# A change to a kernel

A Trainium2 kernel in raw Bass. Each change is traced through the code before it is run; then its result is given, and at the end why.

## The inputs

From the reference program:

~~~python
D_MODEL = 1024
BATCH = 1
SEQ = 1024
DEPTH = 1
MEM_LEN = 256
ROPE_THETA = 10000.0
MAX_POS_OFFSET = 1024
RET_HEADS = 4
RET_DK = 64
RET_DV = 64
RET_CHUNK = 128
RET_W = RET_HEADS * RET_DV
SGU_GROUPS = 4
SGU_DIM = 64
SGU_CHUNK = 128
SGU_W = SGU_GROUPS * SGU_DIM
MLA_HEADS = 8
MLA_Q_RANK = 256
MLA_KV_RANK = 128
MLA_NOPE = 64
MLA_ROPE = 32
MLA_V = 64
MLA_W = MLA_HEADS * MLA_V
ATTN_BLOCK = 128
D_MIX = RET_W + SGU_W + MLA_W
IN_COLS = 4 * RET_W + 2 * SGU_W + MLA_Q_RANK + MLA_KV_RANK + MLA_ROPE
XA_HEADS = 4
XA_DIM = 128
XA_W = XA_HEADS * XA_DIM
N_EXPERTS = 16
N_GROUPS = 4
EXPERTS_PER_GROUP = N_EXPERTS // N_GROUPS
TOP_K = 2
D_EXPERT = 256
DEEPNORM_ALPHA = (2 * DEPTH) ** 0.25
DEEPNORM_BETA = (8 * DEPTH) ** -0.25
LN_EPS = 1e-5
kernel_name = 'hybrid_retention_sgu_mla_moe'
~~~

The reference program's inputs, by name, type and shape:

~~~text
x: float32 [1, 1024, 1024]
mem: float32 [1, 256, 1024]
positions: int32 [1, 1024]
w_in: float32 [1, 1024, 1952]
w_out: float32 [1, 1024, 1024]
sgu_ln_g: float32 [1, 256]
sgu_ln_b: float32 [1, 256]
sgu_w: float32 [1, 4, 128, 128]
sgu_b: float32 [1, 4, 128]
mla_q_norm_g: float32 [1, 256]
mla_w_uq: float32 [1, 256, 768]
mla_kv_norm_g: float32 [1, 128]
mla_w_ukv: float32 [1, 128, 1024]
xa_wq: float32 [1, 1024, 512]
xa_wk: float32 [1, 1024, 512]
xa_wv: float32 [1, 1024, 512]
xa_wo: float32 [1, 512, 1024]
ln_mix_g: float32 [1, 1024]
ln_mix_b: float32 [1, 1024]
ln_xa_g: float32 [1, 1024]
ln_xa_b: float32 [1, 1024]
ln_moe_g: float32 [1, 1024]
ln_moe_b: float32 [1, 1024]
router_w: float32 [1024, 16]
router_bias: float32 [16]
expert_w_gate: float32 [1, 16, 1024, 256]
expert_w_up: float32 [1, 16, 1024, 256]
expert_w_down: float32 [1, 16, 256, 1024]
~~~

## The kernel

This version passes the check below. Parts that the changes do not touch are left out, as marked.

~~~python
import math
import concourse.bass as bass
import numpy as np
from concourse import mybir
f32 = mybir.dt.float32
f32r = mybir.dt.float32r
i32 = mybir.dt.int32
bf16 = mybir.dt.bfloat16
ACT = mybir.ActivationFunctionType
ALU = mybir.AluOpType
AX = mybir.AxisListType
P = 128
# ... lines 13 to 16 left out
RH, RD = 4, 64
# ... lines 18 to 27 left out
CAP = 176
SLOTS = NE * CAP
NOWHERE = 65535
ROW = D + NE + 4
# ... lines 32 to 47 left out
def constants():
# ... lines 49 to 53 left out
    for h in range(RH):
# ... lines 55 to 58 left out
        rows = slice(RD * (h % 2), RD * (h % 2) + RD)
        c[rows, C_QDEC + P * (h // 2):C_QDEC + P * (h // 2) + P] = np.exp(lg[h] * (r + 1))[None, :]
        c[rows, C_ST + h // 2] = np.exp(lg[h] * P)
# ... lines 62 to 69 left out
    def at(name, kib, shape, dt=f32):
        return nc.alloc_sbuf_tensor_at(name, shape, dt, offset=SBUF_BASE + int(kib * 1024))
# ... lines 72 to 74 left out
def project(nc, k):
    at, A = k.at, k.dram
# ... lines 77 to 101 left out
    EARLY, LATE = slice(0, HALF), slice(HALF, S)
# ... lines 103 to 119 left out
    with nc.psum_tensor("unit_ps", [P, 4, 512], f32) as ps, \
# ... lines 121 to 167 left out
        def _(act):
            def split_w(c, s):
# ... lines 170 to 173 left out
                act.activation(whi[:, s, 0:w], wraw[:, s, 0:w], ACT.Copy).then_inc(w_hi_done, 1)
            def split_late(s):
                act.wait_ge(x_late_loaded[s % RAWX], 16 * (s // RAWX + 1))
                act.activation(xhi[:, s, LATE], xraw[:, s % RAWX, LATE], ACT.Copy).then_inc(x_late_hi_done, 1)
            for s in range(KD):
                act.wait_ge(x_loaded[s % RAWX], 16 * (s // RAWX + 1))
                act.activation(xhi[:, s, EARLY], xraw[:, s % RAWX, EARLY], ACT.Copy).then_inc(x_hi_done, 1)
# ... lines 181 to 190 left out
            for u, (c, t) in enumerate(units):
# ... lines 192 to 194 left out
                if c == CH_VG:
                    act.activation(k.rv[:, t, :], ps[:, b, 0:RW], ACT.Copy).then_inc(act_part, 1)
# ... lines 197 to 199 left out
                elif c == CH_UV:
                    act.activation(k.su[:, t, :], ps[:, b, 0:SW], ACT.Copy).then_inc(act_part, 1)
# ... lines 202 to 208 left out
        def _(pe):
            def part(u, s):
# ... lines 211 to 216 left out
                hi, lo = xhi[:, s, t * P:(t + 1) * P], xlo[:, s, t * P:(t + 1) * P]
                o = ps[:, b, 0:w]
                pe.matmul(o, hi, whi[:, s, 0:w], start=(s == 0), stop=False)
                pe.matmul(o, hi, wlo[:, s, 0:w], start=False, stop=False)
                last = pe.matmul(o, lo, whi[:, s, 0:w], start=False, stop=(s == KD - 1))
# ... lines 222 to 234 left out
        def _(dve):
# ... lines 236 to 240 left out
            def split_w(c, s):
# ... lines 242 to 244 left out
                dve.tensor_tensor(wlo[:, s, 0:w], wraw[:, s, 0:w], whi[:, s, 0:w].bitcast(f32), ALU.subtract)\
                   .then_inc(w_lo_done, 1)
            def reduce_angles(s):
# ... lines 248 to 256 left out
                elif s == 3:
                    link(dve.tensor_scalar(turns[:], ang[:], 1.0 / (2 * math.pi), magic, ALU.mult, ALU.add))
                    link(dve.tensor_scalar(turns[:], turns[:], magic, None, ALU.subtract))
# ... lines 260 to 275 left out
            def split_late(s):
                dve.wait_ge(x_late_hi_done, s + 1)
                dve.tensor_tensor(xlo[:, s, LATE], xraw[:, s % RAWX, LATE], xhi[:, s, LATE].bitcast(f32), ALU.subtract)\
                   .then_inc(x_late_lo_done, 1)
            for s in range(KD):
                dve.wait_ge(x_hi_done, s + 1)
                dve.tensor_tensor(xlo[:, s, EARLY], xraw[:, s % RAWX, EARLY], xhi[:, s, EARLY].bitcast(f32), ALU.subtract)\
# ... lines 283 to 291 left out
            for u, (c, t) in enumerate(units):
# ... lines 293 to 302 left out
                if c == CH_QK:
# ... lines 304 to 310 left out
                    dve.tensor_tensor(o4[:, :, 0, :], a4[:, :, 0, :], b4[:, :, 1, :], ALU.subtract)
                    link(dve.tensor_tensor(o4[:, :, 1, :], b4[:, :, 0, :], a4[:, :, 1, :], ALU.add))
                elif c == CH_LAT:
# ... lines 314 to 317 left out
                    dve.tensor_tensor(k.kr[:, t, 0:16], ta[:, 0:16], tb[:, 16:32], ALU.subtract)
# ... lines 319 to 323 left out
                elif c == CH_UV:
# ... lines 325 to 328 left out
                    dve.tensor_scalar(ta[:, 0:SW], ps[:, b, SW:2 * SW], mv[:, 0:1], rs[:, 0:1], ALU.subtract, ALU.mult)\
# ... lines 330 to 357 left out
def prepare(nc, k):
    at, A, cst = k.at, k.dram, k.cst
# ... lines 360 to 374 left out
    on = at("ret_on", 99, [P, RH, RD])
# ... lines 376 to 404 left out
    with nc.psum_tensor("banks2", [P, 8, 512], f32) as ps, \
# ... lines 406 to 415 left out
        def _(pe):
# ... lines 417 to 431 left out
            for t in range(NT):
# ... lines 433 to 444 left out
                for h in (0, 2, 1, 3):
                    r = slice(RD * (h % 2), RD * (h % 2) + RD)
# ... lines 447 to 488 left out
        def _(act):
            def copy_latents(t):
                act.wait_ge(lat_t, t + 1)
                act.activation(lat[:, t % 2, :], ps[:, 0, 0:QR + KVR], ACT.Copy).then_inc(lat_copied, 1)
# ... lines 493 to 495 left out
                act.activation(qkt[:, t % 2, :], ps[:, 1, :], ACT.Copy).then_inc(qk_copied, 1)
            copy_latents(0)
            for t in range(NT):
                tok = slice(t * P, (t + 1) * P)
                act.wait_ge(v_sum, t + 1)
                act.activation(k.v[:, t, :], ps[:, 2, :], ACT.Copy).then_inc(v_copied, 1)
                act.wait_ge(q_sum, t + 1)
                act.activation(qtok[:, t % 2, :, 0:NOPE].rearrange("p (j h) d -> p j h d", j=2),
                               ps[:, 3:5, 0:HD].rearrange("p j (h d) -> p j h d", d=MQ)[:, :, :, 0:NOPE], ACT.Copy)\
# ... lines 505 to 508 left out
                for j in range(2):
                    act.activation(k.kT[0:NOPE, j:MH:2, tok],
                                   ps[NOPE * j:NOPE * (j + 1), 5, :].rearrange("p (h t) -> p h t", t=P), ACT.Copy)\
                       .then_inc(kn_copied, 1)
                act.wait_ge(q_t, t + 1)
                for j in range(2 if t + 1 < NT else 1):
                    act.activation(k.qT[0:MQ, t, 4 * j:4 * j + 4, :],
                                   ps[0:MQ, 3 + j, :].rearrange("p (h t) -> p h t", t=P), ACT.Copy, scale=MLA_SCALE)\
                       .then_inc(qT_copied, 1)
        @block.vector
        def _(dve):
# ... lines 520 to 525 left out
            for t in range(NT):
                b = t % 2
                tok = slice(t * P, (t + 1) * P)
# ... lines 529 to 550 left out
                dve.tensor_tensor(qtok[:, b, :, NOPE:NOPE + 16], ta[:, :, 0:16], tb[:, :, 16:32], ALU.subtract)
# ... lines 552 to 562 left out
                if t + 1 < NT:
                    dve.wait_ge(kv_sum, t + 1)
                    for h in range(RH):
                        r = slice(RD * (h % 2), RD * (h % 2) + RD)
# ... lines 567 to 571 left out
                    for h in range(RH):
                        last = dve.tensor_scalar(on[:, h, :], ps[:, 7, h * RD:(h + 1) * RD], mv4[:, h, 0:1], rs4[:, h:h + 1],
                                                 ALU.subtract, ALU.mult)
# ... lines 575 to 601 left out
def mix_out(nc, k, sps, others, done):
    at, A, cst = k.at, k.dram, k.cst
# ... lines 604 to 630 left out
    class Mix:
# ... lines 632 to 668 left out
        def tensor(pe):
# ... lines 670 to 675 left out
            for t in range(NT):
# ... lines 677 to 685 left out
                for s in range(KD):
                    if t == 0:
                        pe.wait_ge(w_lo, s + 1)
                    hi, lo = mhi[:, t % 2, s, :], mlo[:, t % 2, s, :]
                    for j in range(2):
                        o, c = acc[(t + 1) % 2][:, j, :], slice(512 * j, 512 * j + 512)
                        pe.matmul(o, hi, whi[:, s, c], start=(s == 0), stop=False)
                        pe.matmul(o, hi, wlo[:, s, c], start=False, stop=False)
                        last = pe.matmul(o, lo, whi[:, s, c], start=False, stop=(s == KD - 1))
                last.then_inc(summed, 1)
        @staticmethod
        def split_high(act, s):
# ... lines 698 to 700 left out
            act.activation(whi[:, s, :], wraw[:, s, :], ACT.Copy).then_inc(w_hi, 1)
        @staticmethod
        def scalar(act):
            for t in range(NT):
# ... lines 705 to 709 left out
                act.activation(mhi[:, t % 2].rearrange("p s c -> p (s c)"), tps[:, t % 2].rearrange("p j c -> p (j c)"), ACT.Copy)\
# ... lines 711 to 720 left out
        def split_low(dve, s):
            dve.wait_ge(w_hi, s + 1)
            dve.tensor_tensor(wlo[:, s, :], wraw[:, s, :], whi[:, s, :].bitcast(f32), ALU.subtract).then_inc(w_lo, 1)
        @staticmethod
        def rest(dve, t):
            dve.wait_ge(m_hi, t + 1)
            dve.tensor_tensor(mlo[:, t % 2].rearrange("p s c -> p (s c)"), tps[:, t % 2].rearrange("p j c -> p (j c)"),
                              mhi[:, t % 2].rearrange("p s c -> p (s c)").bitcast(f32), ALU.subtract).then_inc(m_lo, 1)
        @staticmethod
        def vector(dve):
# ... lines 731 to 735 left out
            def norm(t):
                dve.wait_ge(rstd_ready, t + 1)
                link(dve.scalar_tensor_tensor(tmp[:], x1[:, t, 0:D], mv[:, t % 2, 0:1], g[:], ALU.subtract, ALU.mult))
# ... lines 739 to 772 left out
def attend(nc, k):
    at, A, cst = k.at, k.dram, k.cst
# ... lines 775 to 800 left out
        k.sem(n) for n in ("k_hi_made", "q_hi_made", "q_lo_made", "k_lo_made", "k_old_lo_made"))
    on, mv4, rs4, ret_ps = k.ret_last
    nc.clear_and_free_semaphores([s for s in k.used[:older] if s is not k.ret_rstd_ready and s is not k.early_loaded])
    with nc.psum_tensor("s_ps", [P, 2, 2, 512], f32) as sps, \
            nc.psum_tensor("t_ps", [P, 2, 512], f32) as tps, \
            nc.psum_tensor("o_ps", [P, 2, 512], f32) as ops, \
# ... lines 807 to 829 left out
        def _(pe):
            def scores(u):
# ... lines 832 to 841 left out
                for j, (h, a, z) in enumerate(parts(u)):
                    out, keys = sps[:, u % 2, j, 0:(z - a) * P], slice(a * P, z * P)
# ... lines 844 to 899 left out
        def _(act):
            def keys_high(t):
# ... lines 902 to 904 left out
                tok = slice(t * P, (t + 1) * P)
                act.activation(k_hi[0:MQ, :, tok], k.kT[0:MQ, :, tok], ACT.Copy).then_inc(k_hi_made, 1)
            def queries_high(t):
                if t - 2 >= SPLIT:
                    act.wait_ge(scored, units.index((t - 1, 0)))
                act.activation(q_hi[0:MQ, t % 2], k.qT[0:MQ, t], ACT.Copy).then_inc(q_hi_made, 1)
            early = {3: 0, 4: 1, 5: 2, 7: SPLIT}
            for u in range(len(units) + 1):
# ... lines 913 to 928 left out
                if u >= 1:
# ... lines 930 to 934 left out
                    act.activation(probT[:, v % 2, 1, 0:(z - a) * P], tps[:, 1, 0:(z - a) * P], ACT.Copy).then_inc(pT_copied_act, 1)
                if u < KEYS_EARLY:
                    act.wait_ge(keys_sum, u + 1)
                    act.activation(k.xkT[:, u, :], sps[:, 1 - u, 0, 0:MEM], ACT.Copy).then_inc(keys_taken, 1)
# ... lines 939 to 949 left out
        def _(dve):
# ... lines 951 to 961 left out
            def end_retention():
                dve.wait_ge(k.ret_rstd_ready, NT)
                for h in range(RH):
                    last = dve.tensor_scalar(on[:, h, :], ret_ps[:, 7, h * RD:(h + 1) * RD], mv4[:, h, 0:1], rs4[:, h:h + 1],
                                             ALU.subtract, ALU.mult)
# ... lines 967 to 1002 left out
        def _(pool):
            def keys_low(t):
                pool.wait_ge(k_hi_made, t + 1)
                tok = slice(t * P, (t + 1) * P)
                pool.tensor_tensor(k_lo[0:MQ, :, tok], k.kT[0:MQ, :, tok], k_hi[0:MQ, :, tok].bitcast(f32), ALU.subtract)\
                    .then_inc(k_lo_made, 1)
            def queries_low(t):
                pool.wait_ge(q_hi_made, t - SPLIT + 1)
                pool.tensor_tensor(q_lo[0:MQ, t], k.qT[0:MQ, t], q_hi[0:MQ, t % 2].bitcast(f32), ALU.subtract)\
# ... lines 1012 to 1014 left out
            for h in range(0, MH, 2):
                pool.wait_ge(scored, units.index((SPLIT - 1, h)) + 1)
                heads, tok = slice(h, h + 2), slice(0, SPLIT * P)
                pool.tensor_tensor(k_lo[0:MQ, heads, tok], k.kT[0:MQ, heads, tok], k_hi[0:MQ, heads, tok].bitcast(f32), ALU.subtract)\
# ... lines 1019 to 1027 left out
def cross_attend(nc, k):
    at, A, cst = k.at, k.dram, k.cst
# ... lines 1030 to 1080 left out
    in_first = at("in_first_expert", 73, [P, NT, CAP])
    first_ids = at("first_expert_ids", 202.5, [P, CAP])
# ... lines 1083 to 1097 left out
    flat = "p j c -> p (j c)"
    BATCHES = [(0, 4), (4, 6), (6, 8)]
    with nc.psum_tensor("x_tps", [P, 2, 512], f32) as tps, nc.psum_tensor("x_qps", [P, 512], f32) as qps, \
            nc.psum_tensor("x_sps", [P, 2, 512], f32) as sps, nc.psum_tensor("x_ops", [P, 512], f32) as ops, \
            nc.psum_tensor("x_acc", [P, 2, 512], f32) as acc, nc.Block(no_gpsimd_drain=True) as block:
        place_ps = [sps[:, 0, 0:4 * NE], qps[:, 128:128 + 2 * NE], qps[:, 192:192 + 2 * NE]]
        first_ps = [sps[:, 0, 0:2 * CAP], sps[:, 1, 0:2 * CAP], ops[:, 0:2 * CAP], acc[:, 0, 0:2 * CAP]]
        @block.sync
        def _(sp):
            sp.wait_ge(q_lo, KD)
            for s in range(XH):
                sp.dma_start(rawo[:, s, :], A["xa_wo"][s * P:(s + 1) * P, :]).then_inc(o_loaded, 16)
            sp.dma_start(rw[:], A["router_w"].rearrange("(s p) e -> p s e", p=P)).then_inc(rw_loaded, 16)
            sp.dma_start(rb[:], over(A["router_bias"], [P, NE])).then_inc(loaded, 16)
            sp.wait_ge(v_sum, 2)
            sp.dma_start(g[:], over(A["ln_xa_g"], [P, D])).then_inc(loaded, 16)
            sp.dma_start(b[:], over(A["ln_xa_b"], [P, D])).then_inc(loaded, 16)
            sp.wait_ge(w_lo, XH)
            sp.dma_start(k.e_dn[:], A["w_dn"][0].rearrange("s p n -> p s n")).then_inc(k.dn_loaded, 16)
            sp.dma_start(k.g3[:], over(A["ln_moe_g"], [P, D])).then_inc(k.gains_loaded, 16)
            sp.dma_start(k.b3[:], over(A["ln_moe_b"], [P, D])).then_inc(k.gains_loaded, 16)
            sp.wait_ge(q_sum, NT)
            for e in range(2):
                sp.dma_start(k.e_gu[:, e], A["w_gu"][e].rearrange("s p n -> p s n")).then_inc(k.gu_loaded[e], 16)
        @block.tensor
        def _(pe):
            def turn(t):
                if t >= 2:
                    pe.wait_ge(pT_taken, t - 1)
                if t >= 4:
                    pe.wait_ge(x2_copied, t - 3)
                if t == NT - 1:
                    pe.wait_ge(mix_normed, 1)
                for j in range(KD):
                    last = pe.transpose(tps[:, j // 4, (j % 4) * P:(j % 4 + 1) * P], x1[:, t, j * P:(j + 1) * P], ident)
                last.then_inc(x_t, 1)
            def queries(t, parts):
# ... lines 1135 to 1198 left out
            def place(n):
                lo, hi = BATCHES[n]
# ... lines 1201 to 1207 left out
                last = pe.matmul(o, tri[:], sel_b[:, lo:hi, :].rearrange("p t e -> p (t e)"), start=True, stop=(hi == 1))
                for t in range(hi - 1):
                    first = max(t + 1, lo)
                    last = pe.matmul(o[:, NE * (first - lo):NE * (hi - lo)], ones[:],
                                     over(sel_b[:, t:t + 1, :], [P, hi - first, NE]), start=False, stop=(t == hi - 2))
                last.then_inc(placed, 1)
            def outputs(t):
# ... lines 1215 to 1220 left out
                for s in range(XH):
                    for j in range(2):
                        o, c = acc[:, j, :], slice(512 * j, 512 * j + 512)
# ... lines 1224 to 1227 left out
            def first_rows(t, chunks):
                pe.wait_ge(first_made, t + 1)
                for s in chunks:
# ... lines 1231 to 1234 left out
                    last = pe.matmul(first_ps[s // 2][:, (s % 2) * CAP:(s % 2 + 1) * CAP], x1[:, t, s * P:(s + 1) * P], in_first[:, t, :],
# ... lines 1236 to 1297 left out
        def _(act):
            def x_high(t):
# ... lines 1300 to 1302 left out
                act.activation(xhi[:].rearrange(flat), tps[:].rearrange(flat), ACT.Copy).then_inc(x_hi, 1)
            def copy_x2(t):
# ... lines 1305 to 1307 left out
                act.activation(x2T[:].rearrange("p s c -> p (s c)"), tps[:].rearrange(flat), ACT.Copy).then_inc(x2_copied, 1)
# ... lines 1309 to 1313 left out
            for s in range(KD):
                act.activation(k.wq_hi[:, s, :], k.wq_raw[:, s, :], ACT.Copy).then_inc(q_hi, 1)
            for t in range(NT + 1):
                if t:
# ... lines 1318 to 1320 left out
                    act.activation(probT[:].rearrange(flat), tps[:].rearrange(flat), ACT.Copy).then_inc(pT_taken, 1)
                if t < NT:
                    act.wait_ge(q_sum, t + 1)
                    act.activation(qtok[:], qps[:], ACT.Copy, scale=XA_SCALE).then_inc(q_taken, 1)
                if t:
# ... lines 1326 to 1328 left out
                    act.activation(ohi[:].rearrange(flat), ops[:], ACT.Copy).then_inc(o_hi, 1)
                if t < NT:
                    act.wait_ge(q_t, t + 1)
                    act.activation(qT[:].rearrange(flat), qps[:], ACT.Copy).then_inc(qT_taken, 1)
# ... lines 1333 to 1345 left out
                if t == 0:
                    for s in range(XH):
                        act.wait_ge(o_loaded, 16 * XH)
                        act.activation(k.xwo_hi[:, s, :], rawo[:, s, :], ACT.Copy).then_inc(w_hi, 1)
# ... lines 1350 to 1352 left out
            for c in range(4):
                act.wait_ge(first_sum, c + 1)
                act.activation(k.xgT[:, 2 * c:2 * c + 2, :], first_ps[c].rearrange("p (s c) -> p s c", c=CAP), ACT.Copy).then_inc(k.xgT_made, 1)
        @block.vector
        def _(dve):
# ... lines 1358 to 1362 left out
            def x_rest(t):
                dve.wait_ge(x_hi, t + 1)
                dve.tensor_tensor(xlo[:].rearrange(flat), tps[:].rearrange(flat), xhi[:].rearrange(flat).bitcast(f32), ALU.subtract)\
# ... lines 1366 to 1374 left out
            def norm(t):
# ... lines 1376 to 1378 left out
                link(dve.scalar_tensor_tensor(tmp[:], x1[:, t, 0:D], mv[:, t % 2, 0:1], g[:], ALU.subtract, ALU.mult))
# ... lines 1380 to 1390 left out
            def rank_experts(n):
                lo, hi = BATCHES[n]
                t = slice(lo, hi)
                dve.wait_ge(neg_done, hi)
                link(dve.tensor_scalar(neg_exp[:, t, :], neg_exp[:, t, :], 1.0, None, ALU.add))
                link(dve.reciprocal(score[:, t, :], neg_exp[:, t, :]))
                link(dve.tensor_tensor(bia[:, t, :], score[:, t, :], over(rb[:, None, :], [P, hi - lo, NE]), ALU.add))
# ... lines 1398 to 1400 left out
                rank_of(r, beats[:, :, NG * lo:NG * hi, :], v)
# ... lines 1402 to 1404 left out
            def choose(n):
                lo, hi = BATCHES[n]
                t = slice(lo, hi)
                rank_of(best[:, t, :], gbeats[:, :, t, :], gsum[:, t, :])
                link(dve.tensor_scalar(best[:, t, :], best[:, t, :], 1.0, None, ALU.is_lt))
                link(dve.tensor_tensor(sel[:, t, :].rearrange("p t (g e) -> p (t g) e", e=EG), rank[:, t].rearrange("p t g e -> p (t g) e"),
                                       over(best[:, t, :].rearrange("p t g -> p (t g)")[:, :, None], [P, NG * (hi - lo), EG]), ALU.mult))
# ... lines 1412 to 1416 left out
                dve.tensor_tensor(x1[:, t, D:D + NE].rearrange("p t (e g) -> p t g e", g=NG), gate[:, t, :].rearrange("p t (g e) -> p t g e", e=EG),
                                  over(den[:, t][:, :, None, None], [P, hi - lo, NG, EG]), ALU.mult).then_inc(weights_made, 1)
            def number(n):
                lo, hi = BATCHES[n]
                t = slice(lo, hi)
                dve.wait_ge(placed, n + 1)
                at_row = place_ps[n].rearrange("p (t e) -> p t e", e=NE)
                dve.scalar_tensor_tensor(fits[:, t, :], at_row, float(CAP) + 0.5, sel[:, t, :], ALU.is_lt, ALU.mult)
                link(dve.tensor_tensor(val[:, t, :], at_row, over(base[:].rearrange("p g e -> p (g e)")[:, None, :], [P, hi - lo, NE]), ALU.add))
# ... lines 1426 to 1428 left out
                for u in range(lo, hi):
# ... lines 1430 to 1432 left out
                link(dve.tensor_tensor(code[:, t, 1], code[:, t, 1], code[:, t, 0], ALU.subtract))
# ... lines 1434 to 1449 left out
            for s in range(KD):
                dve.wait_ge(q_hi, s + 1)
                dve.tensor_tensor(k.wq_lo[:, s, :], k.wq_raw[:, s, :], k.wq_hi[:, s, :].bitcast(f32), ALU.subtract).then_inc(q_lo, 1)
            dve.wait_ge(mix_rstd, 1)
            link(dve.scalar_tensor_tensor(tmp[:], last, mix_mv[:, 0:1], mix_g[:], ALU.subtract, ALU.mult))
# ... lines 1455 to 1457 left out
            for t in range(NT + 1):
                if t:
                    dve.wait_ge(o_hi, t)
                    dve.tensor_tensor(olo[:].rearrange(flat), ops[:], ohi[:].rearrange(flat).bitcast(f32), ALU.subtract)\
# ... lines 1462 to 1477 left out
                if t == 0:
# ... lines 1479 to 1481 left out
                    for s in range(XH):
                        dve.wait_ge(w_hi, s + 1)
                        dve.tensor_tensor(k.xwo_lo[:, s, :], rawo[:, s, :], k.xwo_hi[:, s, :].bitcast(f32), ALU.subtract).then_inc(w_lo, 1)
# ... lines 1485 to 1498 left out
            link(dve.tensor_tensor(over_cap[:], sel[:], fits[:], ALU.subtract))
# ... lines 1500 to 1507 left out
        def _(pool):
# ... lines 1509 to 1513 left out
            def scatter(n, tiles):
# ... lines 1515 to 1519 left out
                for t in tiles:
                    pool.wait_ge(x2_made, t + 1)
                    for j in range(2):
                        pool.indirect_dma_start(k.xs_dram, bass.IndirectOffsetOnAxis(ap=k.slot[:, t, j:j + 1], axis=0), x1[:, t, :], None,
# ... lines 1524 to 1527 left out
            pool.iota(base[:], [[CAP, NG], [NG * CAP, EG]], base=0, channel_multiplier=0, **imprecise).then_inc(consts_made, 1)
            pool.iota(x1[:, :, R_LOW + 1], [[P, NT]], base=-NOWHERE, channel_multiplier=1, **imprecise).then_inc(consts_made, 1)
            pool.memset(x1[:, :, R_LOW + 2:ROW], 0.0).then_inc(consts_made, 1)
            pool.iota(first_ids[:], [[1, CAP]], base=1, channel_multiplier=0, **imprecise).then_inc(consts_made, 1)
# ... lines 1532 to 1538 left out
                pool.wait_ge(var_ready, t + 1)
                link(pool.tensor_scalar(mv[:, t % 2, 1:2], mv[:, t % 2, 1:2], EPS, None, ALU.add))
                pool.tensor_tensor(rs[:, t % 2:t % 2 + 1], mv[:, t % 2, 1:2], half[:], ALU.pow).then_inc(rstd_ready, 1)
            scatter(0, [1, 2, 3])
            scatter(1, [4, 5])
            scatter(2, [6, 7])
def experts(nc, k):
    at, A, cst = k.at, k.dram, k.cst
    B1 = CAP - P
    ROWS = (P, B1)
    dn_hi = at("e_dn_hi", 12, [P, 2, 4, 512], f32r)
    dn_lo = at("e_dn_lo", 28, [P, 2, 4, 512], f32r)
    rows = [at(f"x_rows{b}", 44 + 8.25 * b, [P, 2, ROW]) for b in range(2)]
    z = [at(f"z{c}", 60.5 + 4 * c, [ROWS[c], D]) for c in range(2)]
    tmp = [at(f"ln3_tmp{c}", 68.5 + 4 * c, [ROWS[c], D]) for c in range(2)]
# ... lines 1554 to 1565 stand in the diff
    wgt = at("slot_weight", 149.5, [P, 2, 2])
    ids = at("slot_ids", 149.53125, [P, 2, 2, 2], i32)
    zsum = at("z_sums", 149.5625, [P, 2, 2])
    nmean = at("z_neg_mean", 149.59375, [P, 2])
    sq = at("z_squares", 149.625, [P, 2])
    rs = at("z_rstd", 149.65625, [P, 2])
    half = at("minus_half", 149.6875, [P, 2])
    share = at("minus_share", 149.71875, [P, 1])
    ident = cst[:, C_ID:C_ID + P]
    gu_loaded, dn_loaded = k.gu_loaded, k.dn_loaded
    rows_loaded = [k.sem("rows_loaded_even"), k.sem("rows_loaded_odd")]
    consts_made, weight_read, ids_read = k.sem("consts7"), k.sem("weight_read"), k.sem("ids_read")
    stats_cleared = k.sem("stats_cleared")
    fields_cleared, high_known, placed_at = k.sem("fields_cleared"), k.sem("high_known"), k.sem("placed_at")
    rows_t, x_done = k.sem("rows_t"), k.sem("xT_done")
    dn_hi_done, dn_lo_done = k.sem("dn_hi_done"), k.sem("dn_lo_done")
    gsum, silu, hmul, hhi_done, hlo_done = k.sem("gu_sum"), k.sem("silu_done"), k.sem("h_mul"), k.sem("hhi_done"), k.sem("hlo_done")
    ysum, z_made, z_stored, held, held_sp = (k.sem(x) for x in ("y_sum", "z_made", "z_stored", "held", "held_sp"))
    low_gathered = [k.sem("low_gathered_even"), k.sem("low_gathered_odd")]
    mean_made, squared, var_made, rstd_made = k.sem("z_mean_made"), k.sem("z_squared"), k.sem("z_var_made"), k.sem("z_rstd_made")
    centred, out_made, out_scattered = k.sem("z_centred"), k.sem("out_made"), k.sem("out_scattered")
# ... lines 1587 to 1593 stand in the diff
        for e in range(NG):
            alone(e)
        with eng.Fori(NG // 2, NE // 2 - 1) as i:
            for b in range(2):
                step(lambda a, c: i * (2 * a) + (b * a + c), lambda a, c: i * a + c, lambda a, c: i * (2 * a) + ((b - NG) * a + c), i * 2 + b, b)
        for e in (NE - 2, NE - 1):
            alone(e)
    def lowest(e):
        return isinstance(e, int) and e < NG
    def is_one_of_last(e, count):
        return isinstance(e, int) and e >= NE - count
    with nc.psum_tensor("rowsT_ps", [P, 3, 512], f32) as tps, nc.psum_tensor("h_ps", [P, 2, 512], f32) as hps, \
            nc.psum_tensor("y_ps", [P, 3, 512], f32) as yps, nc.Block(no_gpsimd_drain=True) as block:
        @block.sync
        def _(sp):
            k.any_over["sp"] = sp.value_load(k.over_flag[0:1, 0:1], min_val=0, max_val=2 * S)
            def hold(sem, value):
                sp.wait_ge(sem, value)
                sp.sem_inc(held_sp, 1)
            def fetch(row, b):
                for c in range(2):
                    sp.dma_start(rows[b][0:ROWS[c], c, :], k.xs_dram[bass.ds(row + c * P, ROWS[c]), :]).then_inc(rows_loaded[b], 16)
            sp.wait_ge(k.rows_scattered, 16 * 2 * NT)
# ... lines 1617 to 1627 stand in the diff
                hold(z_stored, n(32, 128))
                for c in range(2):
# ... lines 1630 to 1635 stand in the diff
        @block.gpsimd
        def _(pool):
            k.any_over["pool"] = pool.value_load(k.over_flag[0:1, 0:1], min_val=0, max_val=2 * S)
            def hold(sem, value):
                pool.wait_ge(sem, value)
                pool.sem_inc(held, 1)
            pool.sem_inc(z_stored, 128)
            pool.sem_inc(out_free, 2)
            pool.sem_inc(rstd_made, 1)
            imprecise = dict(allow_small_or_imprecise_dtypes=True)
            pool.iota(slot_id[:], [[CAP, NE], [P, 2]], base=0, channel_multiplier=1, **imprecise).then_inc(consts_made, 1)
            pool.memset(half[:], -0.5).then_inc(consts_made, 1)
            pool.wait_ge(consts_made, 2)
            def read_fields(col, n, b):
                pool.tensor_copy(wgt[:, b, :], rows[b][:, :, bass.ds(col, 1)].rearrange("p c w -> p (c w)")).then_inc(weight_read, 1)
                hold(placed_at, n)
                pool.tensor_scalar(ids[:, b], where[:], float(NOWHERE), None, ALU.add).then_inc(ids_read, 1)
                hold(ids_read, n)
            def gather_low(b):
                for c in range(2):
                    pool.indirect_dma_start(rows[b][0:ROWS[c], c, 0:D], None, k.z_dram, bass.IndirectOffsetOnAxis(ap=ids[0:ROWS[c], b, c, 0:1], axis=0),
# ... lines 1657 to 1659 left out
            def step(n, h, g_, e, b):
                last = is_one_of_last(e, 1)
                if not last:
                    hold(z_made, n(4, 4))
                    hold(rows_t, n(1, 2))
                    read_fields(n(1, D + 1), n(1, 2), 1 - b)
                    if not (isinstance(e, int) and lowest(e + 1)):
                        hold(z_stored, n(32, 64))
# ... lines 1668 to 1673 left out
                hold(squared, g_(2, 2))
                pool.tensor_scalar(sq[:], sq[:], 1.0 / D, EPS / ALPHA ** 2, ALU.mult, ALU.add).then_inc(var_made, 1)
                hold(var_made, g_(1, 1))
                hold(out_made, g_(2, 2))
                pool.tensor_tensor(rs[:], sq[:], half[:], ALU.pow).then_inc(rstd_made, 1)
                for c in range(2):
                    hold(out_made, g_(2, c + 3))
                    pool.indirect_dma_start(A["out"], bass.IndirectOffsetOnAxis(ap=ids[0:ROWS[c], b, c, 1:2], axis=0), o[c][:], None,
                                            bounds_check=S - 1, oob_is_err=False).then_inc(out_scattered, 16)
                if not is_one_of_last(e, 2):
                    hold(out_scattered, g_(32, 32))
                    pool.sem_inc(out_free, 1)
            def finish_last(g_):
                hold(out_made, g_(2, 2))
                for c in range(2):
                    r = slice(0, ROWS[c])
                    hold(squared, g_(2, c + 1))
                    pool.tensor_scalar(sq[r, c:c + 1], sq[r, c:c + 1], 1.0 / D, EPS / ALPHA ** 2, ALU.mult, ALU.add).then_inc(last_var_made, 1)
                    hold(last_var_made, c + 1)
                    pool.tensor_tensor(rs[r, c:c + 1], sq[r, c:c + 1], half[r, c:c + 1], ALU.pow).then_inc(last_rstd_made, 1)
                for c in range(2):
                    hold(out_made, g_(2, c + 3))
                    pool.indirect_dma_start(A["out"], bass.IndirectOffsetOnAxis(ap=ids[0:ROWS[c], (NE - 1) % 2, c, 1:2], axis=0), tmp[c][:], None,
# ... lines 1697 to 1701 left out
        def _(pe):
            def turn(b, n):
                pe.wait_ge(rows_loaded[b], n)
                for s in range(KD):
                    pe.transpose(tps[:, s // 4, (s % 4) * P:(s % 4 + 1) * P], rows[b][:, 0, s * P:(s + 1) * P], ident)
                for s in range(KD):
                    last = pe.transpose(tps[:, 2, s * B1:(s + 1) * B1], rows[b][0:B1, 1, s * P:(s + 1) * P], ident[0:B1, 0:B1])
                last.then_inc(rows_t, 1)
            pe.wait_ge(k.xgT_made, 4)
            pe.sem_inc(rows_t, 1)
            pe.sem_inc(x_done, 1)
            def step(n, h, g_, e, b):
                last = is_one_of_last(e, 1)
                pe.wait_ge(x_done, n(1, 1))
                pe.wait_ge(gu_loaded[b], h(16, 16))
                for m in range(2):
                    pe.wait_ge(hmul, n(2, m + 1))
                    for gu in range(2):
                        w = slice(gu * DE + m * P, gu * DE + (m + 1) * P)
                        for s in range(KD):
                            end = pe.matmul(hps[:, m, gu * CAP:(gu + 1) * CAP], gate_up[:, b, s, w], xT[:, s, :], start=(s == 0), stop=(s == KD - 1))
                    end.then_inc(gsum, 1)
                if last:
# ... lines 1725 to 1749 stand in the diff
            k.any_over["act"] = act.value_load(k.over_flag[0:1, 0:1], min_val=0, max_val=2 * S)
            def rows_over():
                for j in range(2):
                    act.activation(xT[:, 4 * j:4 * j + 4, 0:P], tps[:, j, :].rearrange("p (s c) -> p s c", c=P), ACT.Copy)
# ... lines 1754 to 1760 stand in the diff
            split_down(0)
            def step(n, h, g_, e, b):
                last = is_one_of_last(e, 1)
                for m in range(2):
                    act.wait_ge(gsum, n(2, m + 1))
                    act.wait_ge(hmul, n(2, m + 1))
# ... lines 1767 to 1773 stand in the diff
                    rows_over()
                    act.wait_ge(dn_loaded, n(16, 32))
                    act.wait_ge(ysum, n(4, 8))
                    split_down(1 - b)
                if lowest(e):
                    return
                for c in range(2):
                    act.wait_ge(mean_made, g_(2, c + 1))
                    act.wait_ge(rstd_made, g_(1, 1))
                    act.activation(junk[0:ROWS[c], :], z[c][:], ACT.Square, bias=nmean[0:ROWS[c], c:c + 1], accum_out=sq[0:ROWS[c], c:c + 1]).then_inc(squared, 1)
                    act.wait_ge(squared, g_(2, c + 1))
            steps(act, step)
        @block.vector
        def _(dve):
            k.any_over["dve"] = dve.value_load(k.over_flag[0:1, 0:1], min_val=0, max_val=2 * S)
# ... lines 1789 to 1795 stand in the diff
            def place(n, b):
                dve.wait_ge(high_known, n)
                dve.tensor_tensor(where[:], rows[b][:, :, R_LOW:R_LOW + 2], over(is_high[:, b, :, None], [P, 2, 2]), ALU.mult).then_inc(placed_at, 1)
            def put_out(n, blocks=range(2)):
                dve.wait_ge(rstd_made, n(1, 1))
                dve.wait_ge(out_free, n(1, 1))
                for c in blocks:
                    r = slice(0, ROWS[c])
                    dve.scalar_tensor_tensor(o[c][:], tmp[c][:], rs[r, c:c + 1], b_[r, :], ALU.mult, ALU.add).then_inc(out_made, 1)
            def mean(c, n):
                r = slice(0, ROWS[c])
                dve.wait_ge(z_made, n(4, 2 * c + 6))
                dve.scalar_tensor_tensor(nmean[r, c:c + 1], zsum[r, c, 0:1], zsum[r, c, 1:2], share[r, :], ALU.add, ALU.mult).then_inc(mean_made, 1)
            def centre(c, g_):
                r = slice(0, ROWS[c])
                dve.wait_ge(mean_made, g_(2, c + 1))
                dve.wait_ge(out_made, g_(2, c + 1))
                dve.scalar_tensor_tensor(tmp[c][:], z[c][:], nmean[r, c:c + 1], g[r, :], ALU.add, ALU.mult).then_inc(centred, 1)
            for b in range(2):
                dve.memset(rows[b][:, 1, D:ROW], 0.0).then_inc(fields_cleared, 1)
            dve.sem_inc(hmul, 2)
            dve.sem_inc(z_made, 4)
            dve.memset(sq[:], float(D)).then_inc(stats_cleared, 1)
            dve.memset(zsum[:], 0.0).then_inc(stats_cleared, 1)
            dve.memset(share[:], -1.0 / D).then_inc(stats_cleared, 1)
            dve.memset(rs[:], 1.0).then_inc(stats_cleared, 1)
            for c in range(2):
                dve.memset(tmp[c][:], 0.0).then_inc(stats_cleared, 1)
            dve.wait_ge(stats_cleared, 6)
            split_down(0, lambda a, c: c)
            dve.wait_ge(k.gains_loaded, 32)
            def step(n, h, g_, e, b):
                last = is_one_of_last(e, 1)
                for m in range(2):
# ... lines 1830 to 1836 stand in the diff
                    put_out(g_)
                if not last:
                    dve.wait_ge(rows_t, n(1, 2))
                    know_high(n(1, 1), 1 - b)
                    dve.wait_ge(ids_read, n(1, 1))
                    place(n(1, 2), 1 - b)
                dve.wait_ge(weight_read, n(1, 1))
                if not lowest(e):
                    dve.wait_ge(low_gathered[b], h(32, 32 - 16 * NG))
                dve.wait_ge(z_stored, n(32, 128))
# ... lines 1847 to 1853 stand in the diff
                    if last and u == 2:
                        centre(0, g_)
                if last:
                    mean(1, n)
                    centre(1, g_)
                    for c in range(2):
                        r = slice(0, ROWS[c])
                        dve.wait_ge(centred, g_(2, c + 1))
                        dve.wait_ge(last_rstd_made, c + 1)
                        dve.scalar_tensor_tensor(tmp[c][:], tmp[c][:], rs[r, c:c + 1], b_[r, :], ALU.mult, ALU.add).then_inc(out_made, 1)
                    return
                if not lowest(e):
                    for c in range(2):
                        mean(c, n)
                    for c in range(2):
# ... lines 1869 to 1878 left out
def overflow(nc, k):
    at, A, cst = k.at, k.dram, k.cst
# ... lines 1881 to 1886 left out
    wgt = at("ov_weight", 74, [P, 1])
# ... lines 1888 to 1907 left out
    with nc.psum_tensor("ovT_ps", [P, 2, 512], f32) as tps, nc.psum_tensor("ov_h_ps", [P, 512], f32) as hps, \
            nc.psum_tensor("ov_y_ps", [P, 2, 512], f32) as yps, nc.Block(no_gpsimd_drain=True) as block:
        @block.sync
        def _(sp):
            with sp.If(k.any_over["sp"] > 0):
                def expert(e):
                    sp.wait_ge(w_used, e + 1)
                    sp.dma_start(gu[:], A["w_gu"][bass.ds(e, 1)].rearrange("a s p n -> p (a s) n")).then_inc(w_loaded, 16)
                    sp.dma_start(dn[:], A["w_dn"][bass.ds(e, 1)].rearrange("a s p n -> p (a s) n")).then_inc(w_loaded, 16)
# ... lines 1917 to 1925 left out
        def _(pool):
            with pool.If(k.any_over["pool"] > 0):
                pool.memset(half[:], -0.5).then_inc(half_made, 1)
                pool.wait_ge(turned, NT)
                for t in range(NT):
                    pool.indirect_dma_start(x2[:, t, 0:D], None, k.z_dram, bass.IndirectOffsetOnAxis(ap=k.slot[:, t, 0:1], axis=0),
# ... lines 1932 to 1937 left out
        def _(pe):
            with pe.If(k.any_over["pe"] > 0):
# ... lines 1940 to 1945 left out
                def tile(n, e, t):
# ... lines 1947 to 1954 left out
                    for j in range(2):
                        for f in range(2):
                            last = pe.matmul(yps[:, j, :], hid[:, f, :], dn[:, 2 * f + j, :], start=(f == 0), stop=(f == 1))
# ... lines 1958 to 1964 left out
        def _(act):
            with act.If(k.any_over["act"] > 0):
                def tile(n, e, t):
# ... lines 1968 to 1972 left out
                    act.activation(ysb[:], yps[:].rearrange("p j c -> p (j c)"), ACT.Copy, scale=wgt[:]).then_inc(y_out, 1)
                over_all(act, lambda e: None, tile)
        @block.vector
        def _(dve):
            with dve.If(k.any_over["dve"] > 0):
# ... lines 1978 to 1982 left out
                def tile(n, e, t):
                    dve.wait_ge(y_out, n + 1)
                    dve.tensor_copy(xs[:], xT[:, bass.ds(t, 1)].rearrange("p t s c -> p (t s) c")).then_inc(staged, 1)
                    dve.tensor_copy(wgt[:], k.comb_over[:, bass.ds(t, 1), bass.ds(e, 1)].rearrange("p t e -> p (t e)")).then_inc(weighted, 1)
# ... lines 1987 to 1990 left out
                    x = x2[:, bass.ds(t, 1), 0:D].rearrange("p t c -> p (t c)")
# ... lines 1992 to 1997 left out
                for t in range(NT):
# ... lines 1999 to 2006 left out
                    dve.scalar_tensor_tensor(tmp[:], x, mv[:, 0:1], g[:], ALU.subtract, ALU.mult).then_inc(chain, 1)
# ... lines 2008 to 2012 left out
def program(nc, A, upto=99):
    k = Shared()
    k.dram = A
    k.at = at = placer(nc)
    k.sem = nc.alloc_semaphore
# ... lines 2018 to 2042 left out
    k.mem_loaded = k.sem("mem_loaded")
    k.wq_hi, k.wq_lo = at("wq_hi", 105, [P, KD, XW], f32r), at("wq_lo", 121, [P, KD, XW], f32r)
    k.xwo_hi, k.xwo_lo = at("xwo_hi", 137, [P, XH, D], f32r), at("xwo_lo", 153, [P, XH, D], f32r)
    k.wq_raw, k.wq_loaded = at("wq_raw", 89, [P, KD, XW]), k.sem("wq_loaded")
    k.memT = at("memT", 62, [P, KD, MEM])
    k.xkT, k.xv = at("xkT", 6, [P, XH, MEM]), at("xv", 16, [P, 2, XW])
    k.mem_early = at("mem_early", 60, [P, KD, MEM])
    k.wk_early = [at(f"xa_wk_early{h}", (68, 52)[h], [P, KD, XD]) for h in range(KEYS_EARLY)]
    k.early_loaded = k.sem("early_loaded")
    k.xs_dram = nc.dram_tensor("slot_rows", [SLOTS, ROW], f32).ap()
    k.z_dram = nc.dram_tensor("slot_sums", [SLOTS, D], f32).ap()
    k.rows_scattered, k.rows_zeroed = k.sem("rows_scattered"), k.sem("rows_zeroed")
    k.slot = at("slots", 11, [P, NT, 2], i32)
    k.any_over = {}
    k.over_flag = at("over_flag", 11.0625, [1, 1], i32)
    k.comb_over = at("combine_over", 11.125, [P, NT, NE])
    k.xgT, k.xgT_made = at("xgT", 137, [P, KD, CAP]), k.sem("first_xgT_made")
    k.e_gu = at("e_gate_up", 105, [P, 2, KD, 512])
    k.e_dn = at("e_down_raw", 89, [P, 4, 512])
    k.gu_loaded, k.dn_loaded = [k.sem("gate_up_loaded_even"), k.sem("gate_up_loaded_odd")], k.sem("down_loaded")
    k.g3, k.b3 = at("ln3_g", 97, [P, D]), at("ln3_b", 101, [P, D])
    k.gains_loaded = k.sem("ln3_gains_loaded")
    phases = [project, prepare, attend, cross_attend, experts, overflow]
    used = []
    for i, f in enumerate(phases[:upto]):
        def sem(name):
            used.append(nc.alloc_semaphore(name))
            return used[-1]
        k.sem, k.used = sem, used
        f(nc, k)
    return k
def layouts(x, mem, positions, w_in, w_out, sgu_ln_g, sgu_ln_b, sgu_w, sgu_b,
            mla_q_norm_g, mla_w_uq, mla_kv_norm_g, mla_w_ukv,
            xa_wq, xa_wk, xa_wv, xa_wo,
            ln_mix_g, ln_mix_b, ln_xa_g, ln_xa_b, ln_moe_g, ln_moe_b,
            router_w, router_bias, expert_w_gate, expert_w_up, expert_w_down):
    c = np.ascontiguousarray
    a = {}
    a["cst"] = constants()
# ... lines 2082 to 2099 left out
    a["w_dn"] = c(expert_w_down[0][RUN].reshape(NE, 2, P, 2, D // 2).transpose(0, 1, 3, 2, 4).reshape(NE, 4, P, D // 2))
# ... lines 2101 to 2112 left out
~~~

## The check

Each version is built for the chip and then run in the instruction-level simulator with its race detector on. The run must end, and the outputs must be finite and agree with the reference within bounds. A version can fail by a data race, a semaphore race, a deadlock, NaN or inf, wrong values, a read of memory that it has not written, or a refusal by the build. The simulator fills memory that was never written with NaN and refuses most reads of bytes that still belong to an earlier tile.

## Change 1, to the kernel above

~~~diff
--- before.py
+++ after.py
@@ -1554,12 +1554,13 @@
     o = [at(f"ln3_out{c}", 76.5 + 4 * c, [ROWS[c], D]) for c in range(2)]
     junk = at("ln3_junk", 84.5, [P, D])
     g, b_ = k.g3, k.b3
-    gate_up, dn_raw = k.e_gu, k.e_dn
+    gate_up, dn_raw = k.e_gu, [k.e_dn, at("e_down_raw_odd", 150, [P, 4, 512])]
+    SMALL = slice(P, CAP)
     xT = k.xgT
     hh = at("h", 143, [P, 2, CAP])
     act_g = at("silu_g", 144.5, [P, 2, CAP])
-    hhi = at("h_hi", 146, [P, 2, CAP], f32r)
-    hlo = at("h_lo", 147.5, [P, 2, CAP], f32r)
+    hhi = at("h_hi", 146, [P, 2, P], f32r)
+    hlo = at("h_lo", 147.5, [P, 2, P], f32r)
     slot_id = at("slot_number", 149, [P, NE, 2])
     is_high = at("slot_is_high", 149.25, [P, 2, 2])
     where = at("slot_where", 149.28125, [P, 2, 2])
@@ -1587,7 +1588,8 @@
     out_free = k.sem("out_free")
     last_var_made, last_rstd_made = k.sem("last_var_made"), k.sem("last_rstd_made")
     UNITS = [(0, 0), (0, 1), (1, 0), (1, 1)]
-    BANK = [0, 1, 2, 0]
+    BANK = [0, 1, 2, 2]
+    FROM = [0, 0, 0, 64]
     def steps(eng, step):
         def alone(e):
             step(lambda a, c: e * a + c, lambda a, c: e // 2 * a + c, lambda a, c: (e - NG) * a + c, e, e % 2)
@@ -1617,11 +1619,8 @@
             sp.wait_ge(fields_cleared, 2)
             for e in range(2):
                 fetch(e * CAP, e)
+            sp.dma_start(dn_raw[1][:], A["w_dn"][1].rearrange("s p n -> p s n")).then_inc(dn_loaded, 16)
             def step(n, h, g_, e, b):
-                last = is_one_of_last(e, 1)
-                if not last:
-                    hold(dn_lo_done, n(4, 4))
-                    sp.dma_start(dn_raw[:], A["w_dn"][bass.ds(n(1, 1), 1)].rearrange("a s p n -> p (a s) n")).then_inc(dn_loaded, 16)
                 if not is_one_of_last(e, 2):
                     hold(gsum, n(2, 2))
                     sp.dma_start(gate_up[:, b], A["w_gu"][bass.ds(n(1, 2), 1)].rearrange("a s p n -> p (a s) n")).then_inc(gu_loaded[b], 16)
@@ -1630,6 +1629,8 @@
                     hold(z_made, n(4, 2 * c + 6))
                     sp.dma_start(k.z_dram[bass.ds(n(CAP, c * P), ROWS[c]), :], z[c][:]).then_inc(z_stored, 16)
                 if not is_one_of_last(e, 2):
+                    hold(ysum, n(4, 12))
+                    sp.dma_start(dn_raw[b][:], A["w_dn"][bass.ds(n(1, 2), 1)].rearrange("a s p n -> p (a s) n")).then_inc(dn_loaded, 16)
                     hold(placed_at, n(1, 1))
                     fetch(n(CAP, 2 * CAP), b)
             steps(sp, step)
@@ -1725,25 +1726,26 @@
                     k.any_over["pe"] = pe.value_load(k.over_flag[0:1, 0:1], min_val=0, max_val=2 * S)
                 else:
                     turn(1 - b, h(32, 32 * (1 + b)))
-                def down(u, f):
-                    c, j = UNITS[u]
+                def down(j, f):
                     w = 2 * f + j
-                    hi, lo = (t[:, f, c * P:c * P + ROWS[c]] for t in (hhi, hlo))
-                    out = yps[0:ROWS[c], BANK[u], :]
+                    hi, lo, out = hhi[:, f, :], hlo[:, f, :], yps[:, j, :]
                     pe.matmul(out, hi, dn_hi[:, b, w, :], start=(f == 0), stop=False)
                     pe.matmul(out, hi, dn_lo[:, b, w, :], start=False, stop=False)
                     return pe.matmul(out, lo, dn_hi[:, b, w, :], start=False, stop=(f == 1))
                 pe.wait_ge(dn_lo_done, n(4, 4))
                 pe.wait_ge(hlo_done, n(2, 1))
-                for u, free in ((0, 4), (1, 2), (2, 3)):
-                    pe.wait_ge(z_made, n(4, free))
-                    down(u, 0)
+                for j in range(2):
+                    pe.wait_ge(z_made, n(4, j + 1))
+                    down(j, 0)
                 pe.wait_ge(hlo_done, n(2, 2))
-                for u in range(3):
-                    down(u, 1).then_inc(ysum, 1)
-                pe.wait_ge(z_made, n(4, 5))
-                down(3, 0)
-                down(3, 1).then_inc(ysum, 1)
+                for j in range(2):
+                    down(j, 1).then_inc(ysum, 1)
+                pe.wait_ge(z_made, n(4, 4))
+                for f in range(2):
+                    for u in (2, 3):
+                        j = UNITS[u][1]
+                        end = pe.matmul(yps[FROM[u]:FROM[u] + B1, BANK[u], :], hh[:, f, SMALL], dn_raw[b][:, 2 * f + j, :], start=(f == 0), stop=(f == 1))
+                end.then_inc(ysum, 2)
             steps(pe, step)
         @block.scalar
         def _(act):
@@ -1754,7 +1756,7 @@
                 act.activation(xT[:, :, P:CAP], tps[:, 2, 0:KD * B1].rearrange("p (s c) -> p s c", c=B1), ACT.Copy).then_inc(x_done, 1)
             def split_down(b):
                 for s in range(4):
-                    act.activation(dn_hi[:, b, s, :], dn_raw[:, s, :], ACT.Copy).then_inc(dn_hi_done, 1)
+                    act.activation(dn_hi[:, b, s, :], dn_raw[b][:, s, :], ACT.Copy).then_inc(dn_hi_done, 1)
             act.sem_inc(ysum, 8)
             act.wait_ge(stats_cleared, 6)
             act.wait_ge(dn_loaded, 16)
@@ -1767,7 +1769,7 @@
                     act.activation(act_g[:, m, :], hps[:, m, 0:CAP], ACT.Silu).then_inc(silu, 1)
                     act.wait_ge(hmul, n(2, m + 3))
                     act.wait_ge(ysum, n(4, 8))
-                    act.activation(hhi[:, m, :], hh[:, m, :], ACT.Copy).then_inc(hhi_done, 1)
+                    act.activation(hhi[:, m, :], hh[:, m, 0:P], ACT.Copy).then_inc(hhi_done, 1)
                 if not last:
                     act.wait_ge(rows_t, n(1, 2))
                     act.wait_ge(gsum, n(2, 2))
@@ -1789,7 +1791,7 @@
             def split_down(b, n):
                 for s in range(4):
                     dve.wait_ge(dn_hi_done, n(4, s + 1))
-                    dve.tensor_tensor(dn_lo[:, b, s, :], dn_raw[:, s, :], dn_hi[:, b, s, :].bitcast(f32), ALU.subtract).then_inc(dn_lo_done, 1)
+                    dve.tensor_tensor(dn_lo[:, b, s, :], dn_raw[b][:, s, :], dn_hi[:, b, s, :].bitcast(f32), ALU.subtract).then_inc(dn_lo_done, 1)
             def know_high(e, b):
                 dve.tensor_tensor(is_high[:, b, :], rows[b][:, :, R_HIGH], slot_id[:, bass.ds(e, 1), :].rearrange("p a c -> p (a c)"), ALU.is_equal)\
                    .then_inc(high_known, 1)
@@ -1830,7 +1832,7 @@
                     dve.wait_ge(silu, n(2, m + 1))
                     dve.tensor_tensor(hh[:, m, :], act_g[:, m, :], hps[:, m, CAP:2 * CAP], ALU.mult).then_inc(hmul, 1)
                     dve.wait_ge(hhi_done, n(2, m + 1))
-                    dve.tensor_tensor(hlo[:, m, :], hh[:, m, :], hhi[:, m, :].bitcast(f32), ALU.subtract).then_inc(hlo_done, 1)
+                    dve.tensor_tensor(hlo[:, m, :], hh[:, m, 0:P], hhi[:, m, :].bitcast(f32), ALU.subtract).then_inc(hlo_done, 1)
                     if last:
                         put_out(g_, [m])
                 if not lowest(e) and not last:
@@ -1847,7 +1849,7 @@
                 for u, (c, j) in enumerate(UNITS):
                     r, f = slice(0, ROWS[c]), slice(512 * j, 512 * j + 512)
                     dve.wait_ge(ysum, n(4, u + 9))
-                    dve.scalar_tensor_tensor(z[c][:, f], yps[r, BANK[u], :], wgt[r, b, c:c + 1], rows[b][r, c, f], ALU.mult, ALU.add,
+                    dve.scalar_tensor_tensor(z[c][:, f], yps[FROM[u]:FROM[u] + ROWS[c], BANK[u], :], wgt[r, b, c:c + 1], rows[b][r, c, f], ALU.mult, ALU.add,
                                              accum_out=zsum[r, c, j:j + 1]).then_inc(z_made, 1)
                     if last and u == 1:
                         mean(0, n)
~~~

### Trace

1. Hunks in order.
 - Buffers: `dn_raw` becomes `[k.e_dn, e_down_raw_odd]`, the second 8 KiB at 150 KiB; `SMALL = slice(128, 176)`; `hhi` and `hlo` shrink to [P, 2, 128].
 - `BANK = [0, 1, 2, 2]` and `FROM = [0, 0, 0, 64]`: units 2 and 3 share PSUM bank 2 at partitions 0 and 64.
 - sync: a load of expert 1 into `dn_raw[1]` before the loop; the `dn_lo_done` hold and its load are removed; a load of expert e+2 into `dn_raw[b]` comes after `hold(ysum, n(4, 12))`. All increment `dn_loaded`.
 - tensor: the first block keeps three products in banks 0 and 1; the small block is plain f32 from `hh` and `dn_raw[b]`, with `then_inc(ysum, 2)`.
 - scalar and vector: splits read `dn_raw[b]`; `hhi`/`hlo` cover 128 columns; the z reads start at `FROM[u]`.

2. Space. `e_down_raw_odd` takes 150 to 158 KiB. Below it, `share` at 149.71875 is 4 bytes, so there is no overlap there. `xwo_lo` (153 to 169) belongs to the earlier phase, and its readers are that phase's PE matmuls; the load sits in the next block, after waits on row scatters. Whether some omitted buffer uses 150 to 158 is not printed. `hhi` is 146 to 147 and `hlo` 147.5 to 148.5; both fit.

3. Shapes. `ROWS = (128, 176 - 128) = (128, 48)`, so B1 = 48. SMALL has 48 columns, and the output `yps[64:112, 2, :]` has 48 partitions. K is 128 on both operands, both f32. N = 512 f32 is one bank. Agreed.

4. Do units 2 and 3, open together in bank 2, clear each other's written bits? The PE order is u2 f0 start, u3 f0 start, u2 f1, u3 f1. Unit 2 writes partitions 0..47 (quadrants 0 and 1), unit 3 writes 64..111 (quadrants 2 and 3). The Trainium skill's PSUM page states that a zero region is the bank times the quadrants written, and that groups in different quadrants of one bank are independent. Closed.

5. Is the DVE operand at partition 64 legal? `scalar_tensor_tensor` reads PSUM from 64, with `rows[b][r, c, f]` and `wgt` in SBUF from 0. Only one tensor input is in PSUM, and only one SBUF tensor input exists, so the two-SBUF-input quadrant hazard does not apply.

6. Bank reuse. `z_made` starts at 4. For expert e, `j + 1` demands 4e+1 and 4e+2, the previous expert's reads of banks 0 and 1. `n(4, 4)` demands 4e+4, both earlier reads of bank 2. For e = 0 these are met by the preset. While DVE reads banks 0 and 1, PE writes bank 2. No collision.

7. `ysum` counts. The preset is 8. Expert e adds 1, 1, 2, reaching 4e+12. DVE waits 4e+9, 4e+10, 4e+11, 4e+12; the last two are met together by the final matmul. Scalar's `n(4, 8)` equals the previous total. The compute increment of 2 is a small doubt, since the overview gives compute semaphores an increment of 1; nothing printed refuses it.

8. `hh` reuse. PE now reads `hh[:, f, SMALL]` late in expert e. DVE overwrites `hh` for e+1 after `silu`, which follows `gsum` for e+1, incremented by later PE matmuls. Matmuls complete in order, so the old read has ended. Its first write is covered too: `hlo_done` follows the DVE multiply, and PE waits `hlo_done` n(2, 2). Closed.

9. `dn_raw` reuse. Load e+2 into buffer b follows `ysum` 4e+12, so PE has finished the raw reads of expert e; PE also waited on `dn_lo_done` 4e+4, so both splits have read the buffer. The bytes are safe against overwriting. PE's own raw read at e is covered for arrival through that split chain, which rests on the `dn_loaded` waits.

10. Do those waits identify one DMA each? Expert 0's load was issued in `cross_attend` by `sp.dma_start(k.e_dn[:], ...).then_inc(k.dn_loaded, 16)`. Experts' sync then runs `wait_ge(k.rows_scattered, ...)`, `wait_ge(fields_cleared, 2)`, the fetches, and the new load of expert 1, incrementing the same `dn_loaded`. None of these printed lines waits on `dn_loaded`; `fields_cleared` comes from two DVE memsets that do not depend on it. Scalar's `act.wait_ge(dn_loaded, 16)` must mean expert 0 alone, yet with two loads outstanding, 16 can be a mix of both. The DMA page of the Trainium skill warns of precisely this: engines finish independently, and two in-flight DMAs on one semaphore can satisfy a threshold before the first has landed. Same-queue issue does not help. An end-of-block wait for DMAs might order this first pair; none is printed.

11. Does the steady state repeat it? In step e, scalar waits `dn_loaded` 16e+32, meaning loads 0..e+1. Sync issues load e+2 in step e after `ysum` 4e+12. PE reaches that count from `hlo_done` for e, `dn_lo_done` 4e+4 and `z_made` 4e+4; scalar's `hhi` copy for e precedes its 16e+32 wait, and expert e's split needs only load e. So at e = 0 nothing says load e+1 has been observed when load e+2 is issued.
 - e = 0: the wait is 32; loads of 1 and 2 may both be in flight.
 - e = 6: the wait is 128.
 - e = 13: the wait is 240.
 - e = 14: the wait is 256, the total, with no later load; sound.

12. Could the removed lines have supplied that order? The old `hold(dn_lo_done, n(4, 4))` put each load after the split of the previous one, which itself followed scalar's wait. At e = 0 the new `hold(ysum, n(4, 12))` proves only expert 0's split, one load short for two buffers. The `z_made` holds at 4e+6 and 4e+8 concern z of expert e. The `gu_loaded` and `rows_loaded` semaphores are split even and odd; `dn_loaded` is not.

13. Weighing: operands, banks, `hh` reuse and counts hold. The unordered increments on `dn_loaded` exist on every schedule as a missing order, at the start and at e = 0. The stale read that could follow is only possible, so the semaphore ambiguity should be reported first. The expected outcome is a semaphore race.

Verdict before the run: it fails with a semaphore race (chance of passing: 10 in 100).

### Result

The version failed with a semaphore race.

~~~text
SemaphoreRace: SP (I-7430) increments semaphore 112:down_loaded from 16 to 32 and is not ordered after Activation (I-8585)'s wait for it >= 16, which can be met by SP (I-5555) (incremented it to 16) and also by this update: on hardware the wait may pass after either.
~~~

## Trying a fix

Step 10 found it: SP I-7430, raising 112:down_loaded from 16 to 32, is expert 1's new load; Activation I-8585 is `act.wait_ge(dn_loaded, 16)`; SP I-5555 is expert 0's load. Step 11's pair at e = 0 is the same slip. One semaphore per buffer supplies the missing identity and keeps both prefetches.

~~~diff
--- before.py
+++ after.py
@@ -1574,5 +1574,5 @@
     share = at("minus_share", 149.71875, [P, 1])
     ident = cst[:, C_ID:C_ID + P]
-    gu_loaded, dn_loaded = k.gu_loaded, k.dn_loaded
+    gu_loaded, dn_loaded = k.gu_loaded, [k.dn_loaded, k.sem("down_loaded_odd")]
     rows_loaded = [k.sem("rows_loaded_even"), k.sem("rows_loaded_odd")]
     consts_made, weight_read, ids_read = k.sem("consts7"), k.sem("weight_read"), k.sem("ids_read")
@@ -1620,5 +1620,5 @@
             for e in range(2):
                 fetch(e * CAP, e)
-            sp.dma_start(dn_raw[1][:], A["w_dn"][1].rearrange("s p n -> p s n")).then_inc(dn_loaded, 16)
+            sp.dma_start(dn_raw[1][:], A["w_dn"][1].rearrange("s p n -> p s n")).then_inc(dn_loaded[1], 16)
             def step(n, h, g_, e, b):
                 if not is_one_of_last(e, 2):
@@ -1631,5 +1631,5 @@
                 if not is_one_of_last(e, 2):
                     hold(ysum, n(4, 12))
-                    sp.dma_start(dn_raw[b][:], A["w_dn"][bass.ds(n(1, 2), 1)].rearrange("a s p n -> p (a s) n")).then_inc(dn_loaded, 16)
+                    sp.dma_start(dn_raw[b][:], A["w_dn"][bass.ds(n(1, 2), 1)].rearrange("a s p n -> p (a s) n")).then_inc(dn_loaded[b], 16)
                     hold(placed_at, n(1, 1))
                     fetch(n(CAP, 2 * CAP), b)
@@ -1760,5 +1760,5 @@
             act.sem_inc(ysum, 8)
             act.wait_ge(stats_cleared, 6)
-            act.wait_ge(dn_loaded, 16)
+            act.wait_ge(dn_loaded[0], 16)
             split_down(0)
             def step(n, h, g_, e, b):
@@ -1775,5 +1775,5 @@
                     act.wait_ge(gsum, n(2, 2))
                     rows_over()
-                    act.wait_ge(dn_loaded, n(16, 32))
+                    act.wait_ge(dn_loaded[1 - b], h(16, 16 * (1 + b)))
                     act.wait_ge(ysum, n(4, 8))
                     split_down(1 - b)
~~~

Load e+2 now shares a semaphore only with load e, whose wait precedes the split that `ysum` 4e+12 proves. The next expert's count is 16(e//2)+16 for even e and 16(e//2)+32 for odd e, which `h(16, 16 * (1 + b))` gives, also inside Fori. One more semaphore is needed. A clash of the 150 to 158 KiB buffer with a left-out one, or a fault in the half-bank groups, could still show; both seem unlikely. Chance of passing: 85 in 100.

The patched version passed the check.

The run confirms that one semaphore per buffer closes the race, at the start and in the loop; the patched version was not run on a chip. It cures the fault and keeps both prefetches, at the cost of one more semaphore. The forecast's "shares a semaphore only with load e" is too narrow: it shares one with every load of its parity, each already waited for. No run tested the loop's hunks alone.

## Why change 1 failed

The deciding rule is the one on the DMA page of the Trainium skill: engines finish independently, and two DMAs in flight on one semaphore can meet a threshold before the first has landed. Before the change, `hold(dn_lo_done, n(4, 4))` put each load after the previous split, hence after scalar's wait. On a chip `split_down(0)` could read stale weights, if both loads are still in flight; not run.

The trace in hindsight. Step 10 decided it, and step 11's recount of the loop holds: the waits are 32, 128 and 240 for e = 0, 6 and 13, and 16·14+32 = 256 for e = 14, sixteen loads.

Step 2 leaves out the printed `xwo_hi` (137 to 153 KiB), of the same earlier phase, which the new buffer also overlaps from 150 to 153 KiB.

Steps 2 and 10 rested partly on left-out lines. The first result settles that no unseen wait orders the first pair. The patched version keeps units 2 and 3 together in bank 2, the buffer at 150 KiB and `then_inc(ysum, 2)`, so for the simulator those doubts close; on a chip, not run.

To carry over. When one DMA staging buffer becomes two and the next load is issued earlier, check that each load that shares a completion semaphore is ordered after the wait that counts the previous load, or after that load's own completion. If it is ordered after neither and a wait counts the previous load without it, restore one of those orders, let the wait count both or give each buffer its own completion semaphore, and make the same check among the loads of one buffer.
